# A change to a kernel

A Trainium2 kernel in raw Bass. Each change is traced through the code before it is run; then its result is given, and at the end why.

## The inputs

From the reference program:

~~~python
D_MODEL = 2048
BATCH = 1
SEQ = 512
DEPTH = 1
DEC_BATCH = 8
DEC_SEQ = 4
PAST_LEN = 4096
PAGE_SIZE = 128
MIX_WIDTH = D_MODEL
GROUP_WIDTH = MIX_WIDTH // 4
HEAD_DIM = 128
N_HEADS_GRP = GROUP_WIDTH // HEAD_DIM
CHUNK_A = 128
POOL_WINDOWS = (2, 4, 8, 16)
POOL_STATE = max(POOL_WINDOWS) - 1
MLSTM_CHUNK = 64
CONV_W = 3
D_FF = ((8 * D_MODEL // 3) + 127) // 128 * 128
N_MEM = 256
MEM_HEADS = 4
MEM_HEAD_DIM = 128
MEM_WIDTH = MEM_HEADS * MEM_HEAD_DIM
N_IN = 10 * GROUP_WIDTH + 2 * N_HEADS_GRP
EPS = 1e-6
kernel_name = 'hybrid_headgroup_decoder_step'
~~~

The reference program's inputs, by name, type and shape:

~~~text
x_prompt: float32 [1, 512, 2048]
x_sample: float32 [8, 4, 2048]
mem_prompt: float32 [1, 256, 2048]
state_pool: float32 [1, 8, 15, 512]
state_conv: float32 [1, 8, 2, 512]
state_mlstm_c: float32 [1, 8, 4, 128, 128]
state_mlstm_n: float32 [1, 8, 4, 128]
state_mlstm_m: float32 [1, 8, 4]
state_ffn_conv: float32 [1, 8, 2, 11008]
cache_mem_k: float32 [1, 8, 256, 4, 128]
cache_mem_v: float32 [1, 8, 256, 4, 128]
norm_mix: float32 [1, 2048]
w_in: float32 [1, 2048, 5128]
w_s: float32 [1, 4, 128, 128]
b_s: float32 [1, 4, 128]
w_pool: float32 [1, 4, 128, 128]
pool_scale: float32 [1, 512]
b_gate: float32 [1, 8]
mlstm_norm: float32 [1, 512]
w_dconv: float32 [1, 3, 512]
w_out: float32 [1, 2048, 2048]
mem_norm: float32 [1, 2048]
w_kv: float32 [1, 2048, 1024]
norm_cross: float32 [1, 2048]
w_q: float32 [1, 2048, 512]
w_o: float32 [1, 512, 2048]
norm_ffn: float32 [1, 2048]
w_up: float32 [1, 2048, 11008]
w_fconv: float32 [1, 3, 11008]
w_down: float32 [1, 5504, 2048]
final_norm: float32 [2048]
~~~

## The kernel

This version passes the check below. Parts that the changes do not touch are left out, as marked.

~~~python
from contextlib import ExitStack
import numpy as np
import concourse.bass as bass
from concourse import mybir
F32 = mybir.dt.float32
F32R = mybir.dt.float32r
ALU = mybir.AluOpType
ACT = mybir.ActivationFunctionType
AX = mybir.AxisListType
P = 128
D = 2048
KD = D // P
SEQ = 512
NB, NT = 8, 4
NS = NB * NT
T = SEQ + NS
TH = T // 2
H = 4
# ... lines 19 to 22 left out
JF = DFF // P
CH = SEQ // P
# ... lines 25 to 51 left out
C_ID, C_ONE, C_TRI = 0, P, 2 * P
C_STRI = 3 * P
C_BLK = C_STRI + NS
C_PF = C_BLK + NB
# ... lines 56 to 58 left out
N_CST = C_EPS + 2
V_MEM, V_MIX, V_CROSS, V_FFN, V_FIN = [KD * n for n in range(5)]
# ... lines 61 to 91 left out
        self.eng, self.sem, self.at = eng, sem, Index(0)
    def __call__(self, ins):
        ins.then_inc(self.sem, 1)
        self.at = self.at + 1
        self.eng.wait_ge(self.sem, self.at.value())
    def enter(self, reg, per, first=0):
        self.start, self.per = self.at.const, per
        self.at = Index(self.at.const - first * per, reg, per)
# ... lines 100 to 102 left out
        self.at = Index(self.start + times * self.per)
class Place:
    def __init__(self, at, spans):
        self.at, self.spans = at, [list(s) for s in spans]
    def take(self, name, shape, dt=F32):
        n = -(-int(np.prod(shape[1:])) * 4 // 32) * 32
        for s in self.spans:
            if s[1] - s[0] >= n:
                s[0] += n
                return self.at(name, s[0] - n, shape, dt)
        raise ValueError(f"no room for {name}")
def build(nc, ins, outs):
    ctx = ExitStack()
    with ctx:
# ... lines 117 to 119 left out
        def at(name, offset, shape, dt=F32):
            return nc.alloc_sbuf_tensor_at(name, shape, dt, offset=base + offset)
        ACT_B, UNIT_B = KD * T * 4, UB * P * 4
        R_X = 0
        R_AH = R_X + ACT_B
# ... lines 125 to 129 left out
        R_CST = R_WL + RING * UNIT_B
# ... lines 131 to 134 left out
        R_FREE = R_MKV + 2 * H * NM * 4
        R_END = (nc.sbuf_usable_end - base) // 32 * 32
# ... lines 137 to 153 left out
        cst = at("cst", R_CST, [P, N_CST])
# ... lines 155 to 163 left out
        mix = Place(at, [(R_X, R_AH), (R_FREE, R_END)])
        qkv = mix.take("qkv", [P, 3, T])
        rows = mix.take("rows", [P, 3, T])
        q_in = mix.take("q_in", [P, T])
        k_tok = mix.take("k_tok", [P, CH + 1, P])
        v_tok = mix.take("v_tok", [P, CH + 1, P + 1])
        q_sum = Place(at, [(R_SQA, R_MKV)])
        q_one = q_sum.take("q_one", [P, NB * NS])
        inter_t = q_sum.take("inter_t", [P, P])
        stack = q_sum.take("stack", [P, NS])
        dmat = mix.take("dmat", [P, CH, P])
        dmat_s = mix.take("dmat_s", [NS, NS])
        state = mix.take("state", [P, CH, P + 1])
        c_smp = mix.take("c_smp", [P, NB, P])
        n_smp = mix.take("n_smp", [P, H, NB])
        cols = mix.take("cols", [P, 2, CH + 1, H])
        nq = mix.take("nq", [P, NS])
        h_tmp = mix.take("h_tmp", [P, NS])
        va_t = mix.take("va_t", [P, T])
        va_tok = mix.take("va_tok", [P, CH + 1, P])
        bs_t = mix.take("bs_t", [P, T])
        ws_t = mix.take("ws_t", [P, P])
        wd_t = mix.take("wd_t", [NS, NS])
        wp_t = mix.take("wp_t", [P, P])
        pe1 = mix.take("pe1", [P, PEXT])
# ... lines 189 to 195 stand in the diff
        scan_s = [gt.take(f"scan_s{n}", [H, NB, 2 + NT]) for n in range(2)]
        f_row = gt.take("f_row", [H, T])
        b_row = gt.take("b_row", [H, T])
        a_row = gt.take("a_row", [H, T])
        m_row = gt.take("m_row", [H, T])
        w_row = gt.take("w_row", [H, T])
        r3 = gt.take("r3", [H, 3, T])
        m_prev = gt.take("m_prev", [H, CH])
        ms_in = gt.take("ms_in", [H, NB])
        q_t = at("q_t", R_FREE, [P, H, T])
        assert R_FREE + H * T * 4 <= R_END
        vc_t = at("vc_t", R_AH, [P, NB, MT, GW])
        assert NB * MT * GW * 4 + 2 * NB * NS * 4 <= ACT_B and MT * GW == H * NM
        R_O = R_AL + FREE_LO * T * 4
        o_hi = at("o_hi", R_O, [P, H, T], F32R)
        o_lo = at("o_lo", R_O + H * T * 4, [P, H, T], F32R)
        cross = Place(at, [(R_AL, R_O)])
        prob = [cross.take(f"prob{n}", [P, H, NM]) for n in range(2)]
        prob_t = [cross.take(f"prob_t{n}", [P, H * MT, P]) for n in range(2)]
        top = [cross.take(f"top{n}", [P, H]) for n in range(2)]
        neg_top = [cross.take(f"neg_top{n}", [P, H]) for n in range(2)]
# ... lines 217 to 232 left out
        ps_a = ctx.enter_context(nc.psum_tensor("ps_a", [P, 2, 512], F32))
        ps_b = ctx.enter_context(nc.psum_tensor("ps_b", [P, 2, 512], F32))
        b4, b5, b6, b7 = ps_a[:, 0, :], ps_a[:, 1, :], ps_b[:, 0, :], ps_b[:, 1, :]
# ... lines 236 to 273 left out
        g_cols = sem("g_cols")
# ... lines 275 to 284 left out
        k_copied = sem("k_copied")
        prods = sem("prods")
# ... lines 287 to 290 left out
        sums = sem("sums")
# ... lines 292 to 329 left out
        p_zero = sem("p_zero")
        s_padded = sem("s_padded")
        s_attended = sem("s_attended")
        s_copied = sem("s_copied")
        s_flipped = sem("s_flipped")
        s_hi_done = sem("s_hi_done")
        s_lo_done = sem("s_lo_done")
        fs_in = sem("fs_in")
        g_conv = sem("g_conv")
        g_silu = sem("g_silu")
        h_prod = sem("h_prod")
        h_hi_done = sem("h_hi_done")
        h_lo_done = sem("h_lo_done")
        gained = sem("gained")
        y_done = sem("y_done")
        y_out = sem("y_out")
        stored = sem("stored")
        dve_order = sem("dve_order")
        wall, x_d = ins["wall"], ins["x"]
        scratch = nc.dram_tensor("gate_rows", (H, 3, T), F32, kind="Internal").ap()
        K_MEM, K_MIX, K_Y, K_CROSS, K_FFN = [KD * n for n in range(5)]
        S_MIX, S_CROSS, S_FFN, S_FIN = range(4)
# ... lines 352 to 357 stand in the diff
            return ap.rearrange("p (a b) -> p a b", a=2)
        def out_view(o):
            q = o.mod(2)
            return ps_out[:, 2 * q:2 * q + 2, 0:TH]
        def out_bank(o, n):
            return ps_out[:, 2 * o.mod(2) + n, :]
        def memory_bank(o):
            return ps_a[:, o - 4, 0:NM] if o in (4, 5) else ps_out[:, o % 4, 0:NM]
        def split_place(n):
            if n.reg is None and n.const >= U_LDN + RING:
                return l_hi[:, n.const - U_LDN - RING, :], l_lo[:, n.const - U_LDN - RING, :]
            return w_hi[:, n.mod(RING), :], w_lo[:, n.mod(RING), :]
        def last_bank(i):
            return ps_out[:, (2 * (O_LDN % 2) + i) % 4, 0:TH]
        def half(ap, n):
            return ap[:, n * TH:(n + 1) * TH]
        def smp(ap, before):
            return ap[:, before + SEQ:before + SEQ + NB * (before + NT)].rearrange("p (b t) -> p b t", t=before + NT)
        def by_smp(ap):
            return ap.rearrange("p (b t) -> p b t", t=NT)
        def eps(n=P):
            return cst[0:n, C_EPS:C_EPS + 1]
        block = ctx.enter_context(nc.Block())
        @block.sync
        def _(sp):
# ... lines 383 to 393 left out
            sp.dma_start(cst[:, :], ins["cst"]).then_inc(cst_in, 16)
# ... lines 395 to 418 left out
        def _(pool):
# ... lines 420 to 423 left out
            def squares(group, n):
                if group:
                    pool.wait_ge(ssq, group)
                for k in range(KD):
# ... lines 428 to 431 left out
                    else:
                        pool.wait_ge(sq_added, c)
                        nc.gpsimd.tensor_tensor(sq_sum[:, 0:n], sq_sum[:, 0:n], sq_tmp[:, c % 2, 0:n],
                                                ALU.add).then_inc(sq_added, 1)
# ... lines 436 to 447 left out
            pool.wait_ge(g_cols, 2)
            pool.dma_start(n_smp[:, :, :], ins["n_smp"]).then_inc(smp_in, 16)
            def head_loads(h, i):
                pool.dma_start(rows[:, :, :], scratch[h].partition_broadcast(P)).then_inc(rows_in, 16)
                pool.dma_start(c_smp[:, :, :], ins["c_smp"][h]).then_inc(c_in, 16)
# ... lines 453 to 458 left out
                nc.gpsimd.tensor_tensor(ws_t[:, :], ws_t[:, :], cst[:, C_TRI:C_TRI + P],
                                        ALU.mult).then_inc(ws_ready, 1)
                nc.gpsimd.tensor_tensor(wd_t[:, :], wd_t[:, :], cst[0:NS, C_STRI:C_STRI + NS],
# ... lines 462 to 464 left out
            def head_stores(h, i, last=False):
# ... lines 466 to 473 left out
                pool.dma_start(outs["c_s"][h], c_smp[:, :, :]).then_inc(c_out, 16)
# ... lines 475 to 513 left out
            for n in range(2):
                for k in range(KD - n):
# ... lines 516 to 519 left out
                    else:
                        pool.wait_ge(sq_added, c)
                        nc.gpsimd.tensor_tensor(half(sq_sum, n), half(sq_sum, n), sq_tmp[:, c % 2, 0:TH],
                                                ALU.add).then_inc(sq_added, 1)
# ... lines 524 to 530 left out
        def _(act):
            def split_hi(n):
# ... lines 533 to 538 left out
                nc.scalar.activation(split_place(n)[0], w_raw[:, s, :], ACT.Copy).then_inc(hi_ready, 1)
# ... lines 540 to 547 left out
            def rms_root(group, dst, n=T):
                act.wait_ge(ssq, group + 1)
                nc.scalar.activation(halves(dst), ps_b[:, :, 0:n // 2], ACT.Sqrt, bias=eps(),
                                     scale=1.0 / D).then_inc(root, 1)
            def act_chunks(u, src, dst, gain=None, before={}):
                for k in range(KD):
# ... lines 554 to 557 left out
                    scale = 1.0 if gain is None else vec[:, gain + k:gain + k + 1]
                    nc.scalar.activation(dst[:, k, :], src[:, k, :], ACT.Copy, scale=scale).then_inc(act_hi, 1)
# ... lines 560 to 564 left out
            for k in range(KD):
# ... lines 566 to 569 left out
                nc.scalar.activation(m_hi[:, k, :], m_raw[:, k, :], ACT.Copy,
                                     scale=vec[:, V_MEM + k:V_MEM + k + 1]).then_inc(act_hi, 1)
# ... lines 572 to 576 left out
            for o in range(1, 8):
# ... lines 578 to 581 left out
                if o == 4:
                    act.wait_ge(cst_in, 16)
                    act.wait_ge(mem_ssq, 1)
                    nc.scalar.activation(rstd_m, ps_b[:, 0, 0:NM], ACT.Sqrt, bias=eps(),
                                         scale=1.0 / D).then_inc(mem_root, 1)
                for k in range(done, min(done + 3, KD) if o > 1 else 0):
                    if k % 4 == 0:
                        act.wait_ge(x_in[k // 4], 16)
                    nc.scalar.activation(a_hi[:, k, :], x_t[:, k, :], ACT.Copy,
                                         scale=vec[:, V_MIX + k:V_MIX + k + 1]).then_inc(act_hi, 1)
# ... lines 592 to 598 left out
            for m in range(MT):
                nc.scalar.activation(mv_t[:, m, :], ps_a[:, m, :], ACT.Copy).then_inc(mv_ready, 1)
# ... lines 601 to 603 left out
                    y = y_t[:, y_at("C", j), :]
                    nc.scalar.activation(y, y, ACT.Sigmoid).then_inc(o_gate, 1)
                else:
                    y = y_t[:, y_at("A", j - H), :]
                    nc.scalar.activation(y, y, ACT.Gelu_apprx_tanh).then_inc(u_act, 1)
            splits(Index(U_PRE))
            rms_root(S_MIX, rstd[:, :])
            act.wait_ge(f_ready, 1)
            nc.scalar.activation(m_row[:, :], f_row[:, :], ACT.Exp).then_inc(f_exp, 1)
            act.wait_ge(f_exp1, 1)
            nc.scalar.activation(w_row[:, :], m_row[:, :], ACT.Ln).then_inc(f_log, 1)
            for j in range(1, 5):
                splits(Index(U_PRE + 2 * j))
                o_or_u(j - 1)
            act.wait_ge(g_rows, 1)
            nc.scalar.activation(r3[:, 1, :], r3[:, 1, :], ACT.Exp, scale=-1.0).then_inc(g_exps, 1)
            nc.scalar.activation(r3[:, 2, :], w_row[:, :], ACT.Exp, scale=-1.0).then_inc(g_exps, 1)
            nc.scalar.activation(b_row[:, :], b_row[:, :], ACT.Exp).then_inc(g_exps, 1)
            for j in range(5, 8):
                splits(Index(U_PRE + 2 * j))
                o_or_u(j - 1)
            act.wait_ge(g_tr, 1)
# ... lines 626 to 632 stand in the diff
                def slot(j):
                    splits(Index(U_MIX + 2 * (j + PAN * h)))
                slot(0)
                slot(1)
                slot(2)
                slot(3)
                act.wait_ge(clamped, (i + 1).value())
                nc.scalar.activation(dmat[:, :, :], dmat[:, :, :], ACT.Exp).then_inc(decayed, 1)
                nc.scalar.activation(dmat_s[:, :], dmat_s[:, :], ACT.Exp).then_inc(decayed, 1)
                slot(4)
                act.wait_ge(tok_tr, (i + 1).value())
# ... lines 644 to 651 stand in the diff
                nc.scalar.activation(va_t[:, :], va_t[:, :], ACT.Gelu_apprx_tanh).then_inc(v_act, 1)
                slot(5)
                slot(6)
                act.wait_ge(h_ready, (i + 1).value())
                nc.scalar.activation(q_in[:, :], h_t, ACT.Square).then_inc(h_sq, 1)
                slot(7)
                act.wait_ge(va_tr, (i + 1).value())
                nc.scalar.activation(va_tok[:, 0:CH, :].rearrange("p c d -> p (c d)"), b4, ACT.Copy).then_inc(va_copied, 1)
                nc.scalar.activation(va_tok[0:NS, CH, :], b5[0:NS, 0:P], ACT.Copy).then_inc(va_copied, 1)
                nc.scalar.activation(q_in[:, 0:SEQ], b7, ACT.Sqrt, bias=eps(), scale=1.0 / P).then_inc(h_root, 1)
                nc.scalar.activation(q_in[:, SEQ:T], b6[:, 0:NS], ACT.Sqrt, bias=eps(), scale=1.0 / P).then_inc(h_root, 1)
            act.wait_ge(b_done, H - 1)
            act_chunks(U_OUT, y_t, a_hi, before={
                y_at("C", H - 1): lambda: act.wait_ge(c_done, H),
                y_at("D", H - 1): lambda: act.wait_ge(d_done, H),
                y_at("A", H - 1): lambda: act.wait_ge(a_done, H),
                y_at("B", H - 1): lambda: act.wait_ge(b_done, H)})
            def square_x(first, group, m):
                act.wait_ge(evacuated, (m + (first + 1)).value())
                c = m + group * KD
                act.wait_ge(sq_added, (c - 1).value())
# ... lines 673 to 687 left out
            def exps(i):
# ... lines 689 to 691 left out
                for h in range(H):
                    nc.scalar.activation(prob[i % 2][:, h, :], ps_score[i % 2][:, h // 2, h % 2 * NM:(h % 2 + 1) * NM],
                                         ACT.Exp, bias=neg_top[i % 2][:, h:h + 1], scale=SCALE,
                                         accum_out=p_sum[i % 2][:, h:h + 1]).then_inc(exped, 1)
            def exps_s():
                act.wait_ge(s_topped, 1)
                nc.scalar.activation(prob_s[:, :], ps_sscore, ACT.Exp, bias=s_neg[:, :], scale=SCALE,
                                     accum_out=s_sum[:, :]).then_inc(s_exped, 1)
            def turn_left(i):
# ... lines 701 to 703 left out
                nc.scalar.activation(prob_t[i % 2][:, 0:4, :], b6.rearrange("p (n t) -> p n t", n=4),
                                     ACT.Copy).then_inc(turn_a, 1)
            def out_hi(i):
                act.wait_ge(attended, i + 1)
                nc.scalar.activation(o_hi[:, :, P * i:P * i + P], ps_value[i % 2], ACT.Copy).then_inc(o_hi_done, 1)
# ... lines 709 to 719 left out
            nc.scalar.activation(o_tok[:, :], ps_svalue, ACT.Copy).then_inc(s_copied, 1)
# ... lines 721 to 724 left out
            nc.scalar.activation(o_hi[:, :, SEQ:T], ps_sflip.rearrange("p (h t) -> p h t", h=H), ACT.Copy)\
                .then_inc(s_hi_done, 1)
            for m in range(KD):
# ... lines 728 to 730 left out
                nc.scalar.activation(a_hi[:, m, :], x_t[:, m, :], ACT.Copy,
                                     scale=vec[:, V_FFN + m:V_FFN + m + 1]).then_inc(act_hi, 1)
            split_hi(Index(U_FFN + 2))
            split_hi(Index(U_FFN + 3))
            def hidden(u0, j, c, first):
# ... lines 736 to 743 left out
                nc.scalar.activation(h_hi[:, j, 0:SEQ], cv[0][:, 0:SEQ], ACT.Copy).then_inc(h_hi_done, 1)
                nc.scalar.activation(by_smp(h_hi[:, j, SEQ:T]), smp(cv[0], 2)[:, :, 0:NT], ACT.Copy).then_inc(h_hi_done, 1)
# ... lines 746 to 755 left out
            def final_root(n):
                act.wait_ge(ssq, S_FIN + n + 1)
                nc.scalar.activation(half(rstd, n), ps_b[:, n, 0:TH], ACT.Sqrt, bias=eps(), scale=1.0 / D).then_inc(root, 1)
            def final_square(i):
# ... lines 760 to 765 left out
                if n:
                    act.wait_ge(sq_done, c + 1)
                    nc.scalar.activation(x, x, ACT.Copy, scale=vec[:, V_FIN + m:V_FIN + m + 1]).then_inc(gained, 1)
# ... lines 769 to 779 left out
        def _(pe):
            def ident(n=P):
                return cst[0:n, C_ID:C_ID + n]
            def ones(n=P, m=P):
                return cst[0:n, C_ONE:C_ONE + m]
# ... lines 785 to 817 left out
            def sum_squares(group, n=T):
                pe.wait_ge(sq_added, (group + 1) * KD)
                for k in range(2):
                    m = nc.tensor.matmul(ps_b[:, k, 0:n // 2], ones(), sq_sum[:, k * n // 2:(k + 1) * n // 2],
                                         start=True, stop=True)
                m.then_inc(ssq, 1)
            def keep_warm(n):
                for _ in range(n):
                    nc.tensor.matmul(b4[:, 0:P], ident(), ones(), start=True, stop=True)
# ... lines 827 to 845 left out
            def memory_squares(first):
                for k in range(first, first + KD // 2):
                    pe.wait_ge(mem_sq, k + 1)
                    m = nc.tensor.matmul(ps_b[:, 0, 0:NM], ones(), m_sq[:, k, :], start=k == 0, stop=k == KD - 1)
                if first:
                    m.then_inc(mem_ssq, 1)
            pe.wait_ge(warm_in, 1)
            for _ in range(WARM_FIRST):
                nc.tensor.matmul(b4[:, 0:P], sq_tmp[:, 0, 0:P], sq_tmp[:, 0, P:2 * P], start=True, stop=True)
            memory_output(0, chunk_waits(K_MEM))
            memory_output(1)
            pe.wait_ge(cst_in, 16)
            memory_output(2, between=lambda: memory_squares(0))
            memory_output(3, between=lambda: memory_squares(KD // 2))
            for o in range(4, 8):
                memory_output(o)
            output(Index(O_GATE), Index(U_GATE), a_hi, a_lo, wait_chunk=chunk_waits(K_MIX))
            pe.wait_ge(evacuated, O_MEM + 8)
            for h in range(H):
                for m in range(MT):
                    t = nc.tensor.transpose(ps_a[:, m, P * h:P * h + P], vt_mem[:, h, P * m:P * m + P], ident())
            t.then_inc(mv_tr, 1)
            def gates_by_token():
# ... lines 869 to 878 stand in the diff
                    output(i.times(PAN) + (O_MIX + j), i.times(2 * PAN) + (U_MIX + 2 * j), a_hi, a_lo)
                slot(0)
                slot(1)
                slot(2)
                slot(3)
                pe.wait_ge(evacuated, (i.times(PAN) + O_MIX + 3).value())
                for c in range(CH):
                    nc.tensor.transpose(b4[:, P * c:P * c + P], qkv[:, 1, P * c:P * c + P], ident())
# ... lines 887 to 894 stand in the diff
                pe.wait_ge(prods, (i + 1).value())
                pe.wait_ge(c_in, (i + 1).times(16).value())
                for b in range(NB):
                    j = b % 4
                    m = nc.tensor.matmul(b5[NS * j:NS * j + NS, P:2 * P], q_one[:, NS * b:NS * b + NS], c_smp[:, b, :],
                                         start=b < 4, stop=b >= 4)
                m.then_inc(inter, 1)
                pe.wait_ge(k_copied, (i + 1).times(CH + 1).value())
                for c in range(CH):
# ... lines 904 to 913 stand in the diff
                pe.wait_ge(chained, (i.times(2) + 1).value())
                for c in range(CH):
                    m = nc.tensor.matmul(b4[:, P * c:P * c + P], v_tok[:, c, 0:P], dmat[:, c, :],
                                         start=True, stop=c == 0)
                    if c:
# ... lines 919 to 925 stand in the diff
                nc.tensor.matmul(b7, ones(), q_in[:, 0:SEQ], start=True, stop=True)
                nc.tensor.matmul(b6[:, 0:NS], ones(), q_in[:, SEQ:T], start=True, stop=True)
                pe.wait_ge(v_act, (i + 1).value())
                for c in range(CH):
                    nc.tensor.transpose(b4[:, P * c:P * c + P], va_t[:, P * c:P * c + P], ident())
                nc.tensor.transpose(b5[0:NS, 0:P], va_t[:, SEQ:T], ident()).then_inc(va_tr, 1)
                slot(7)
                pe.wait_ge(va_copied, (i + 1).times(2).value())
                pe.wait_ge(ws_ready, (i + 1).times(2).value())
                for c in range(CH):
                    nc.tensor.matmul(b4[:, P * c:P * c + P], va_tok[:, c, :], ws_t[:, :], start=True, stop=True)
                nc.tensor.matmul(b5[:, 0:NS], va_tok[0:NS, CH, :], wd_t[:, :], start=True, stop=True)
                pe.wait_ge(h_root, (i + 1).times(2).value())
                pe.wait_ge(pooled, (i + 1).value())
                pe.wait_ge(wp_in, (i + 1).times(16).value())
                nc.tensor.matmul(b6[:, 0:TH], wp_t[:, :], y_t[:, y_at("B", h), 0:TH], start=True, stop=True)
                nc.tensor.matmul(b7[:, 0:TH], wp_t[:, :], y_t[:, y_at("B", h), TH:T], start=True, stop=True).then_inc(mixed, 1)
            def token_squares():
                pe.wait_ge(mem_root, 1)
                sum_squares(S_MIX)
            for j in range(2 * H):
# ... lines 947 to 980 left out
            def turn_s():
                pe.wait_ge(s_normed, 1)
                for m in range(MT):
                    t = nc.tensor.transpose(ps_sturn[:, P * m:P * m + P], prob_s[:, P * m:P * m + P], ident())
# ... lines 985 to 993 left out
            def turn(i):
# ... lines 995 to 998 left out
                for h in range(H):
                    for m in range(MT):
                        n = h * MT + m
                        t = nc.tensor.transpose(ps_b[:, n // 4, n % 4 * P:n % 4 * P + P],
                                                prob[i % 2][:, h, P * m:P * m + P], ident())
# ... lines 1004 to 1036 left out
            nc.tensor.transpose(ps_sflip, o_tok[:, :], ident()).then_inc(s_flipped, 1)
# ... lines 1038 to 1110 left out
            def final_sum(n):
                pe.wait_ge(sq_added, (S_FIN + n + 1) * KD - n)
                m = nc.tensor.matmul(ps_b[:, n, 0:TH], ones(), half(sq_sum, n), start=True, stop=n == 0)
                if n:
                    c = (S_FIN + n + 1) * KD - 1
                    pe.wait_ge(sq_done, c + 1)
                    m = nc.tensor.matmul(ps_b[:, n, 0:TH], ones(), sq_tmp[:, c % 2, 0:TH], start=False, stop=True)
# ... lines 1118 to 1131 left out
        def _(dve):
            tt, ts, stt = nc.vector.tensor_tensor, nc.vector.tensor_scalar, nc.vector.scalar_tensor_tensor
            copy = nc.vector.tensor_copy
# ... lines 1135 to 1143 left out
            def chunk_lo(count, dst, src, hi, gain=None):
# ... lines 1145 to 1147 left out
                else:
                    stt(dst, src, vec[:, gain:gain + 1], hi, ALU.mult, ALU.subtract).then_inc(act_lo, 1)
# ... lines 1150 to 1165 left out
            def add_to_x(o, m):
                tt(halves(x_t[:, m, :]), out_view(o), halves(x_t[:, m, :]), ALU.add).then_inc(evacuated, 1)
            def conv3(dst, src, taps):
                n = CEXT - 2
                link(ts(dst[:, 0:n], src[:, 0:n], taps(0), None, ALU.mult))
                link(stt(dst[:, 0:n], src[:, 1:n + 1], taps(1), dst[:, 0:n], ALU.mult, ALU.add))
                return stt(dst[:, 0:n], src[:, 2:n + 2], taps(2), dst[:, 0:n], ALU.mult, ALU.add)
# ... lines 1173 to 1202 left out
            def token_square(k):
                c = S_MIX * KD + k
                dve.wait_ge(sq_done, c + 1)
                if k == 0:
                    copy(sq_sum[:, :], sq_tmp[:, c % 2, :]).then_inc(sq_added, 1)
                else:
                    dve.wait_ge(sq_added, c)
                    tt(sq_sum[:, :], sq_sum[:, :], sq_tmp[:, c % 2, :], ALU.add).then_inc(sq_added, 1)
# ... lines 1211 to 1219 left out
            def by_chunk(row):
                return row.rearrange("p (c t) -> p c t", t=P)
            SHIFTS_P, SHIFTS_S = [1 << n for n in range(7)], [1, 2]
            def gates_1():
# ... lines 1224 to 1229 left out
                link(ts(gate[:, :], gate[:, :], vec[:, V_BG:V_BG + 1], None, ALU.add))
                link(copy(b_row[:, :], gate[32:32 + H, :]))
                stt(f_row[:, :], b_row[:, :], -1.0, b_row[:, :], ALU.mult, ALU.min).then_inc(f_ready, 1)
                dve.wait_ge(f_exp, 1)
                ts(m_row[:, :], m_row[:, :], 1.0, None, ALU.add).then_inc(f_exp1, 1)
            def gates_2():
                dve.wait_ge(f_log, 1)
                lp, ls = scan_p[0][:, :, P // 2:], scan_s[0][:, :, 2:]
                stt(lp, by_chunk(b_row[:, 0:SEQ]), 0.0, by_chunk(w_row[:, 0:SEQ]), ALU.min, ALU.subtract)
                link(stt(ls, by_smp(b_row[:, SEQ:T]), 0.0, by_smp(w_row[:, SEQ:T]), ALU.min, ALU.subtract))
                bp = scan(scan_p, P // 2, SHIFTS_P, ALU.add)
                bs = scan(scan_s, 2, SHIFTS_S, ALU.add)
                copy(by_chunk(b_row[:, 0:SEQ]), bp)
                link(copy(by_smp(b_row[:, SEQ:T]), bs))
                link(tt(a_row[:, :], gate[0:H, :], b_row[:, :], ALU.subtract))
            def gates_3():
# ... lines 1246 to 1249 left out
                copy(scan_p[0][:, :, P // 2:], by_chunk(a_row[:, 0:SEQ]))
                link(copy(scan_s[0][:, :, 2:], by_smp(a_row[:, SEQ:T])))
# ... lines 1252 to 1254 left out
                for c in range(CH):
                    t1 = P * c + P
                    link(ts(m_row[:, P * c:t1], top_p[:, c, :], m_prev[:, c:c + 1], None, ALU.max))
                    if c < CH - 1:
                        link(tt(m_prev[:, c + 1:c + 2], b_row[:, t1 - 1:t1], m_row[:, t1 - 1:t1], ALU.add))
                dve.wait_ge(smp_in, 16)
                link(tt(by_smp(m_row[:, SEQ:T]), top_s, ms_in[:, :].unsqueeze(2).broadcast_to([H, NB, NT]), ALU.max))
            def gates_4():
                m_p, m_s = by_chunk(m_row[:, 0:SEQ]), by_smp(m_row[:, SEQ:T])
                ts(r3[:, 0, :], m_row[:, :], -1.0, None, ALU.mult)
                tt(by_chunk(r3[:, 1, 0:SEQ]), m_p, m_prev[:, :].unsqueeze(2).broadcast_to([H, CH, P]), ALU.subtract)
                tt(by_smp(r3[:, 1, SEQ:T]), m_s, ms_in[:, :].unsqueeze(2).broadcast_to([H, NB, NT]), ALU.subtract)
                link(tt(w_row[:, :], b_row[:, :], m_row[:, :], ALU.add))
                tt(by_chunk(b_row[:, 0:SEQ]), by_chunk(a_row[:, 0:SEQ]), m_p[:, :, P - 1:P].broadcast_to([H, CH, P]),
                   ALU.subtract)
                tt(by_smp(b_row[:, SEQ:T]), by_smp(a_row[:, SEQ:T]), m_s[:, :, NT - 1:NT].broadcast_to([H, NB, NT]),
# ... lines 1271 to 1285 left out
            dve.wait_ge(g_cols, 2)
# ... lines 1287 to 1290 left out
            def head(h, i, last=False):
# ... lines 1292 to 1295 left out
                def col(t, n):
                    return t[:, bass.ds(h + n, 1)]
                splits(u_(0))
                evac(o_(0), u_(0) + 1, qkv[:, 0, :])
                splits(u_(1))
                summed(u_(1) + 1)
                stt(halves(qkv[:, 1, :]), out_view(o_(1)), SCALE, halves(rstd[:, :]), ALU.mult, ALU.mult)\
                    .then_inc(evacuated, 1)
                splits(u_(2))
                evac(o_(2), u_(2) + 1, qkv[:, 2, :])
                dve.wait_ge(evacuated, (o_(2) + 1).value())
                dve.wait_ge(rows_in, (i + 1).times(16).value())
                link(tt(q_in[:, :], qkv[:, 0, :], rows[:, 1, :], ALU.mult))
                tt(by_smp(nq[:, :]), by_smp(q_in[:, SEQ:T]),
                   n_smp[:, h, :].unsqueeze(2).broadcast_to([P, NB, NT]), ALU.mult)
                far = (NB - 1) * (NS + NT)
                copy(q_one[:, 0:far].rearrange("p (b x) -> p b x", x=NS + NT)[:, :, 0:NT], by_smp(q_in[:, SEQ:T - NT]))
                copy(q_one[:, far:far + NT], q_in[:, T - NT:T])
                for c in range(CH):
                    ts(dmat[:, c, :], rows[:, 0, P * c:P * c + P], cols[:, 0, c, bass.ds(h, 1)], 0.0, ALU.add, ALU.min)
                ts(dmat_s[:, :], rows[0:NS, 0, SEQ:T], cols[0:NS, 0, CH, bass.ds(h, 1)], 0.0, ALU.add, ALU.min)\
                    .then_inc(clamped, 1)
                splits(u_(3))
                evac(o_(3), u_(3) + 1, va_t[:, :])
                splits(u_(4))
                dve.wait_ge(tok_tr, (i + 1).value())
                copy(v_tok[:, 0:CH, 0:P], b5.rearrange("p (c d) -> p c d", d=P))
                dve.wait_ge(decayed, (i + 1).times(2).value())
                link(tt(dmat[:, :, :].rearrange("p c t -> p (c t)"), b7, dmat[:, :, :].rearrange("p c t -> p (c t)"),
# ... lines 1325 to 1339 stand in the diff
                fac = [cst[:, bass.ds(h * 4 + (C_PF + k), 1)] for k in range(4)]
                y_b = y_t[:, y_at("B", h), :]
                t_p, t_s = qkv[:, 1, 0:PST + SEQ], rows[:, 0, 0:NB * (PST + NT)].rearrange("p (b t) -> p b t", b=NB)
                e_p, e_s = pe2[:, 0:PST + SEQ], smp(pe2, PST)
                link(stt(pe2[:, 1:PEXT], pe1[:, 0:PEXT - 1], fac[0], pe1[:, 1:PEXT], ALU.mult, ALU.add))
                stt(t_p[:, 3:], e_p[:, 1:PST + SEQ - 2], fac[1], e_p[:, 3:], ALU.mult, ALU.add)
                link(stt(t_s[:, :, 3:], e_s[:, :, 1:PST + NT - 2], fac[1], e_s[:, :, 3:], ALU.mult, ALU.add))
                stt(e_p[:, 7:], t_p[:, 3:PST + SEQ - 4], fac[2], t_p[:, 7:], ALU.mult, ALU.add)
                link(stt(e_s[:, :, 7:], t_s[:, :, 3:PST + NT - 4], fac[2], t_s[:, :, 7:], ALU.mult, ALU.add))
                stt(y_b[:, 0:SEQ], e_p[:, 7:PST + SEQ - 8], fac[3], e_p[:, PST:], ALU.mult, ALU.add)
                link(stt(by_smp(y_b[:, SEQ:T]), e_s[:, :, 7:PST + NT - 8], fac[3], e_s[:, :, PST:], ALU.mult, ALU.add))
                inv = cst[:, bass.ds(h * (PST + 1) + C_INV, PST)]
                link(tt(y_b[:, 0:PST], y_b[:, 0:PST], inv, ALU.mult))
                tt(y_b[:, 0:PST], y_b[:, 0:PST], pe1[:, PST:2 * PST], ALU.subtract)
                stt(y_b[:, PST:SEQ], y_b[:, PST:SEQ], col(cst, C_PW), pe1[:, 2 * PST:PST + SEQ], ALU.mult, ALU.subtract)
                stt(by_smp(y_b[:, SEQ:T]), by_smp(y_b[:, SEQ:T]), col(cst, C_PW), smp(pe1, PST)[:, :, PST:],
                    ALU.mult, ALU.subtract).then_inc(pooled, 1)
                splits(u_(5))
                dve.wait_ge(updates, (i + 1).value())
                link(copy(state[:, 0, :], update(0)))
                for c in range(1, CH):
                    dec = rows[:, 1, P * c + P - 1:P * c + P]
# ... lines 1362 to 1368 stand in the diff
                copy(den_t[:, 0:P], dmat[:, 0, :])
                for c in range(1, CH):
                    m = stt(den_t[:, P * c:P * c + P], q_in[:, P * c:P * c + P], state[:, c - 1, P:P + 1], dmat[:, c, :],
                            ALU.mult, ALU.add)
                m.then_inc(chained, 1)
                y_d = y_t[:, y_at("D", h), :]
                evac(o_(5), u_(5) + 1, y_d)
                splits(u_(6))
                dve.wait_ge(sums, (i + 1).value())
                stt(q_in[:, 0:SEQ], b7, -1.0, rows[:, 2, 0:SEQ], ALU.mult, ALU.max)
                link(stt(q_in[:, SEQ:T], b5[:, 64:64 + NS], -1.0, rows[:, 2, SEQ:T], ALU.mult, ALU.max))
                tt(q_in[:, 0:SEQ], b7, q_in[:, 0:SEQ], ALU.max)
                link(tt(q_in[:, SEQ:T], b5[:, 64:64 + NS], q_in[:, SEQ:T], ALU.max))
                link(nc.vector.reciprocal(q_in[:, :], q_in[:, :]))
                tt(h_t[:, 0:SEQ], b4, q_in[:, 0:SEQ], ALU.mult)
# ... lines 1384 to 1390 stand in the diff
                evac_ext(o_(6), u_(6) + 1, dx_e, 2)
                tt(dx_e[:, 2:2 + SEQ], dx_e[:, 2:2 + SEQ], y_d[:, 0:SEQ], ALU.mult)
                link(tt(smp(dx_e, 2)[:, :, 2:], smp(dx_e, 2)[:, :, 2:], by_smp(y_d[:, SEQ:T]), ALU.mult))
                link(conv3(dcv, dx_e, lambda k: vec[:, bass.ds(h * 3 + (V_DC + k), 1)]))
                splits(u_(7))
                y_c = y_t[:, y_at("C", h), :]
                dve.wait_ge(h_root, (i + 1).times(2).value())
                link(nc.vector.reciprocal(q_in[:, :], q_in[:, :]))
                link(tt(h_t, h_t, q_in[:, :], ALU.mult))
                stt(y_c, h_t, col(vec, V_MN), y_c, ALU.mult, ALU.mult).then_inc(c_done, 1)
                if last:
                    dve.wait_ge(b_done, H - 1)
                    for k in range(y_at("C", h) + 1):
                        if k == y_at("C", h):
                            dve.wait_ge(c_done, H)
                        mix_lo(k)
                evac(o_(7), u_(7) + 1, y_d)
                dve.wait_ge(evacuated, (o_(7) + 1).value())
                tt(y_d[:, 0:SEQ], y_d[:, 0:SEQ], dcv[:, 0:SEQ], ALU.mult)
                tt(by_smp(y_d[:, SEQ:T]), by_smp(y_d[:, SEQ:T]), smp(dcv, 2)[:, :, 0:NT], ALU.mult).then_inc(d_done, 1)
                dve.wait_ge(mixed, (i + 1).value())
                dve.wait_ge(a_in, (i + 1).times(48).value())
                y_a = y_t[:, y_at("A", h), :]
                tt(va_t[:, 0:SEQ], b4, bs_t[:, 0:SEQ], ALU.add)
                link(tt(h_tmp[:, :], b5[:, 0:NS], bs_t[:, SEQ:T], ALU.add))
                tt(y_a[:, 0:SEQ], va_t[:, 0:SEQ], y_a[:, 0:SEQ], ALU.mult)
                tt(y_a[:, SEQ:T], h_tmp[:, :], y_a[:, SEQ:T], ALU.mult).then_inc(a_done, 1)
                if last:
                    dve.wait_ge(d_done, H)
                    mix_lo(y_at("D", h))
                ts(halves(y_b), ps_b[:, :, 0:TH], col(vec, V_PS), None, ALU.mult).then_inc(b_done, 1)
# ... lines 1422 to 1427 stand in the diff
            dve.wait_ge(u_act, H)
            dve.wait_ge(o_gate, H)
            for h in range(H - 1):
                head(h, Index(h))
            head(H - 1, Index(H - 1), last=True)
            dve.wait_ge(b_done, H)
            mix_lo(y_at("B", H - 1))
            splits(Index(U_OUT))
            def out_proj(j, split=True):
                if split:
                    splits(j.times(2) + U_OUT)
                summed(j.times(2) + (U_OUT + 1))
                add_to_x(j + O_OUT, j.value())
            dve.wait_ge(x_back[0], 16)
            out_proj(Index(0), split=False)
            out_proj(Index(1))
            for n in range(1, 4):
                dve.wait_ge(x_back[n], 16)
            for m in range(2, KD - 2):
                out_proj(Index(m))
            out_proj(Index(KD - 2))
            splits(Index(U_OUT + 2 * (KD - 1)))
# ... lines 1450 to 1461 left out
            def tops(i):
                dve.wait_ge(scored, i + 1)
                link(nc.vector.tensor_reduce(top[i % 2][:, :], ps_score[i % 2].rearrange("p a (h m) -> p (a h) m", m=NM),
                                             AX.X, ALU.max))
                ts(neg_top[i % 2][:, :], top[i % 2][:, :], -SCALE, None, ALU.mult).then_inc(topped, 1)
            def over_sum(i):
                dve.wait_ge(exped, H * (i + 1))
                link(nc.vector.reciprocal(p_inv[i % 2][:, :], p_sum[i % 2][:, :]))
                tt(prob[i % 2][:, :, :], prob[i % 2][:, :, :], p_inv[i % 2][:, :].unsqueeze(2).broadcast_to([P, H, NM]),
# ... lines 1471 to 1474 left out
            for k in range(2):
                two = q_t[:, 2 * k:2 * k + 2, :]
                copy(q_pad[k][:, :, 0:far].rearrange("p h (b x) -> p h b x", x=NS + NT)[:, :, :, 0:NT],
                     two[:, :, SEQ:T - NT].rearrange("p h (b t) -> p h b t", t=NT))
                m = copy(q_pad[k][:, :, far:far + NT], two[:, :, T - NT:T])
            m.then_inc(pad_ready, 1)
            def turn_right(i):
# ... lines 1482 to 1484 left out
                copy(prob_t[i % 2][:, 4:8, :], b7.rearrange("p (n t) -> p n t", n=4)).then_inc(turn_v, 1)
# ... lines 1486 to 1493 left out
            link(nc.vector.tensor_reduce(s_top[:, :], ps_sscore, AX.X, ALU.max))
# ... lines 1495 to 1505 left out
            copy(p_pad[:, :, :].rearrange("p n (b x) -> p n b x", x=NS + NT)[:, :, :, 0:NT],
# ... lines 1507 to 1572 left out
            def final_norm(n, k):
                y = half(x_t[:, k, :], n)
                stt(y, y, vec[:, V_FIN + k:V_FIN + k + 1], half(rstd, n), ALU.mult, ALU.mult).then_inc(y_done, 1)
            normed_y = 0
            for i in range(2 * KD):
# ... lines 1578 to 1582 left out
                tt(x, last_bank(i), x, ALU.add).then_inc(evacuated, 1)
# ... lines 1584 to 1592 left out
            for k, end in Y_PARTS[1]:
                y = x_t[:, k:end, TH:T]
                tt(y, y, half(rstd, 1).unsqueeze(1).broadcast_to([P, end - k, TH]), ALU.mult).then_inc(y_done, end - k)
def weight_units(i):
    def cols(w, a):
# ... lines 1598 to 1603 left out
    at = 0
# ... lines 1605 to 1608 left out
    for n in range(8):
        put(panel(cols(i["w_kv"][0], P * n)))
# ... lines 1611 to 1614 left out
    for part in (6, 0):
        for h in range(H):
            put(panel(cols(w_in, part * GW + P * h)))
    for h in range(H):
        for part in (3, 4, 5, 1, 2, 8, 9, 7):
            put(panel(cols(w_in, part * GW + P * h)))
    w_out = i["w_out"][0].reshape(4, H, P, D)[["ABCD".index(x) for x in MIXERS]].swapaxes(0, 1).reshape(D, D)
    for m in range(KD):
        put(panel(cols(w_out, P * m)))
    for m in range(H):
        put(panel(cols(i["w_q"][0], P * m)))
    for m in range(0, KD, 2):
        put(panel(np.concatenate([cols(w_o, P * m), cols(w_o, P * m + P)])))
    for c0 in range(0, JF, GRP):
        n = min(GRP, JF - c0)
        for c in range(c0, c0 + n):
            put(panel(cols(w_up, P * c)))
            put(panel(cols(w_up, DFF + P * c)))
        rows = w_down[P * c0:P * (c0 + n)]
        if n == GRP:
            for m in range(KD):
                put(panel(cols(rows, P * m)))
        else:
            for m in range(0, KD, 2):
                two = np.concatenate([cols(rows, P * m), cols(rows, P * m + P)])
# ... lines 1640 to 1642 left out
def constants():
    c = np.zeros((P, N_CST), np.float32)
    c[:, C_ID:C_ID + P] = np.eye(P)
    c[:, C_ONE:C_ONE + P] = 1
    c[:, C_TRI:C_TRI + P] = np.triu(np.ones((P, P)))
    for b in range(NB):
        s = slice(NT * b, NT * b + NT)
        c[s, C_STRI + NT * b:C_STRI + NT * b + NT] = np.triu(np.ones((NT, NT)))
        c[s, C_BLK + b] = 1
# ... lines 1652 to 1665 left out
    for at, name in ((V_MEM, "mem_norm"), (V_MIX, "norm_mix"), (V_CROSS, "norm_cross"), (V_FFN, "norm_ffn")):
# ... lines 1667 to 1674 left out
def laid_out(i):
# ... lines 1676 to 1679 left out
    for b in range(NB):
        s = slice(NT * b, NT * b + NT)
# ... lines 1682 to 1685 left out
    pair = by_feature(up).reshape(P, 2, JF, NB, 2).transpose(0, 2, 1, 3, 4).reshape(P, 2 * JF, 2 * NB)
    taps = by_feature(i["w_fconv"][0]).reshape(P, 2, JF, 3).transpose(0, 2, 1, 3).reshape(P, 2 * JF, 3)
    heads = lambda a: a.reshape(NB, -1, H, P).transpose(2, 3, 0, 1)
    return {
# ... lines 1690 to 1692 left out
        "cst": constants(),
# ... lines 1694 to 1696 left out
        "c_smp": i["state_mlstm_c"][0].transpose(1, 3, 0, 2),
# ... lines 1698 to 1705 left out
        "ffn_st": pair,
# ... lines 1707 to 1743 left out
~~~

## The check

Each version is built for the chip and then run in the instruction-level simulator with its race detector on. The run must end, and the outputs must be finite and agree with the reference within bounds. A version can fail by a data race, a semaphore race, a deadlock, NaN or inf, wrong values, a read of memory that it has not written, or a refusal by the build. The simulator fills memory that was never written with NaN and refuses most reads of bytes that still belong to an earlier tile.

## Change 1, to the kernel above

~~~diff
--- before.py
+++ after.py
@@ -189,7 +189,10 @@
         pe2 = mix.take("pe2", [P, PEXT])
         dx_e, dcv = pe1[:, 0:CEXT], pe2[:, 0:CEXT]
         den_t, h_t = qkv[:, 1, 0:SEQ], qkv[:, 1, :]
-        vws = [qkv[:, 2, 0:4 * P], qkv[:, 0, 0:4 * P]]
+        vws = qkv[:, 2, 0:2 * P]
+        RT = P // NS
+        own_two = mix.take("own_two", [P, RT, 2])
+        own = mix.take("own", [P, 2])
         gt = Place(at, [(R_X + 3 * T * 4, R_AH)])
         gate = gt.take("gate", [P, T])
         scan_p = [gt.take(f"scan_p{n}", [H, CH, P // 2 + P]) for n in range(2)]
@@ -352,6 +355,8 @@
         def update(c):
             return b4[:, (P + 1) * c:(P + 1) * c + P + 1] if c < CH - 1 else b7[:, 0:P + 1]
         N_AT = P + 4
+        def pair(j):
+            return b6[:, 0:2 * P] if j % 2 == 0 else b5[:, 2 * P:4 * P]
         def y_at(mixer, h):
             return h * 4 + MIXERS.index(mixer)
         def halves(ap):
@@ -626,7 +631,7 @@
             act.wait_ge(rows_out, 32)
             by_tok = b4[:, 0:2 * (CH + 1) * H].rearrange("p (q c h) -> p q c h", q=2, h=H)
             nc.scalar.activation(cols[:, :, 0:CH, :], by_tok[:, :, 0:CH, :], ACT.Copy).then_inc(g_cols, 1)
-            nc.scalar.activation(cols[0:NS, :, CH, :], by_tok[0:NS, :, CH, :], ACT.Copy).then_inc(g_cols, 1)
+            nc.scalar.activation(cols[:, :, CH, :], by_tok[:, :, CH, :], ACT.Copy).then_inc(g_cols, 1)
             o_or_u(7)
             for h in range(H):
                 i = Index(h)
@@ -644,8 +649,8 @@
                 for c in range(CH):
                     nc.scalar.activation(k_tok[:, c, :], b4[:, P * c:P * c + P], ACT.Copy,
                                          scale=cols[:, 1, c, bass.ds(h, 1)]).then_inc(k_copied, 1)
-                nc.scalar.activation(k_tok[0:NS, CH, :], b6[0:NS, 0:P], ACT.Copy,
-                                     scale=cols[0:NS, 1, CH, bass.ds(h, 1)]).then_inc(k_copied, 1)
+                nc.scalar.activation(k_tok[:, CH, :], b6[:, 0:P], ACT.Copy,
+                                     scale=cols[:, 1, CH, bass.ds(h, 1)]).then_inc(k_copied, 1)
                 act.wait_ge(inter, (i + 1).value())
                 nc.scalar.activation(inter_t[:, :], b5[:, P:2 * P], ACT.Copy).then_inc(inter_in, 1)
                 act.wait_ge(evacuated, (i.times(PAN) + O_MIX + 4).value())
@@ -869,10 +874,12 @@
                 pe.wait_ge(g_exps, 3)
                 pe.wait_ge(mv_ready, MT)
                 for q, row in enumerate((a_row, b_row)):
-                    for c in range(CH + 1):
-                        r = P if c < CH else NS
+                    for c in range(CH):
                         n = (q * (CH + 1) + c) * H
-                        t = nc.tensor.transpose(b4[0:r, n:n + H], row[:, P * c:P * c + r], ident(H))
+                        nc.tensor.transpose(b4[:, n:n + H], row[:, P * c:P * c + P], ident(H))
+                    n = (q * (CH + 1) + CH) * H
+                    for j in range(RT):
+                        t = nc.tensor.matmul(b4[NS * j:NS * j + NS, n:n + H], row[:, SEQ:T], ident(H), start=True, stop=True)
                 t.then_inc(g_tr, 1)
             def head(h, i):
                 def slot(j):
@@ -887,8 +894,10 @@
                     nc.tensor.transpose(b5[:, P * c:P * c + P], qkv[:, 2, P * c:P * c + P], ident())
                     nc.tensor.matmul(b7[:, P * c:P * c + P], qkv[:, 1, P * c:P * c + P], qkv[:, 0, P * c:P * c + P],
                                      start=True, stop=True)
-                nc.tensor.transpose(b6[0:NS, 0:P], qkv[:, 1, SEQ:T], ident())
-                nc.tensor.transpose(b6[0:NS, P:2 * P], qkv[:, 2, SEQ:T], ident())
+                for j in range(RT):
+                    nc.tensor.matmul(b6[NS * j:NS * j + NS, 0:P], qkv[:, 1, SEQ:T], ident(), start=True, stop=True)
+                for j in range(RT):
+                    nc.tensor.matmul(b6[NS * j:NS * j + NS, P:2 * P], qkv[:, 2, SEQ:T], ident(), start=True, stop=True)
                 nc.tensor.matmul(b6[0:NS, 2 * P:2 * P + NS], qkv[:, 1, SEQ:T], qkv[:, 0, SEQ:T],
                                  start=True, stop=True).then_inc(tok_tr, 1)
                 slot(4)
@@ -904,10 +913,12 @@
                     nc.tensor.matmul(update(c), k_tok[:, c, :], v_tok[:, c, :], start=True, stop=True)
                 nc.tensor.matmul(b7[:, N_AT:N_AT + NB], k_tok[0:NS, CH, :], cst[0:NS, C_BLK:C_BLK + NB],
                                  start=True, stop=True)
-                nc.tensor.matmul(b6, k_tok[0:NS, CH, :], vws[0][0:NS, :], start=True, stop=True)
                 pe.wait_ge(inter_in, (i + 1).value())
-                nc.tensor.matmul(b5[:, 64:64 + NS], ones(NS), dmat_s[:, :], start=True, stop=False)
-                nc.tensor.matmul(b5[:, 64:64 + NS], ones(), nq[:, :], start=False, stop=True)
+                for j in range(2):
+                    r = slice(NS * j, NS * j + NS)
+                    nc.tensor.matmul(pair(j), k_tok[r, CH, :], vws[r, :], start=True, stop=True)
+                nc.tensor.matmul(b5[:, 64:64 + NS], ones(), nq[:, :], start=True, stop=False)
+                nc.tensor.matmul(b5[:, 64:64 + NS], ones(NS), dmat_s[:, :], start=False, stop=True)
                 nc.tensor.matmul(b5[:, 0:NS], inter_t[:, :], stack[:, :], start=True, stop=False)
                 nc.tensor.matmul(b5[:, 0:NS], v_tok[0:NS, CH, 0:P], dmat_s[:, :], start=False, stop=True).then_inc(updates, 1)
                 slot(5)
@@ -919,7 +930,10 @@
                         m = nc.tensor.matmul(b4[:, P * c:P * c + P], state[:, c - 1, 0:P], q_in[:, P * c:P * c + P],
                                              start=False, stop=True)
                 nc.tensor.matmul(b7, ones(), den_t, start=True, stop=True)
-                nc.tensor.matmul(b6, k_tok[0:NS, CH, :], vws[1][0:NS, :], start=True, stop=True).then_inc(sums, 1)
+                for j in range(2, RT):
+                    r = slice(NS * j, NS * j + NS)
+                    m = nc.tensor.matmul(pair(j), k_tok[r, CH, :], vws[r, :], start=True, stop=True)
+                m.then_inc(sums, 1)
                 slot(6)
                 pe.wait_ge(h_sq, (i + 1).value())
                 pe.wait_ge(chained, (i + 1).times(2).value())
@@ -1325,15 +1339,11 @@
                         ALU.mult))
                 tt(dmat[:, :, :], dmat[:, :, :], cst[:, C_TRI:C_TRI + P].unsqueeze(1).broadcast_to([P, CH, P]), ALU.mult)
                 dve.wait_ge(k_copied, (i + 1).times(CH + 1).value())
-                copy(v_tok[0:NS, CH, 0:P], b6[0:NS, P:2 * P])
+                copy(v_tok[:, CH, 0:P], b6[:, P:2 * P])
                 link(tt(dmat_s[:, :], b6[0:NS, 2 * P:2 * P + NS], dmat_s[:, :], ALU.mult))
                 tt(dmat_s[:, :], dmat_s[:, :], cst[0:NS, C_STRI:C_STRI + NS], ALU.mult)
-                for k in range(2):
-                    blk = cst[0:NS, C_BLK + 4 * k:C_BLK + 4 * k + 4]
-                    m = tt(vws[k][0:NS, :].rearrange("p (b d) -> p b d", d=P),
-                           v_tok[0:NS, CH, 0:P].unsqueeze(1).broadcast_to([NS, 4, P]),
-                           blk.unsqueeze(2).broadcast_to([NS, 4, P]), ALU.mult)
-                m.then_inc(prods, 1)
+                tt(vws.rearrange("p (b d) -> p b d", d=P), v_tok[:, CH, 0:P].unsqueeze(1).broadcast_to([P, 2, P]),
+                   own[:, :].unsqueeze(2).broadcast_to([P, 2, P]), ALU.mult).then_inc(prods, 1)
                 link(nc.vector.memset(pe1[:, 0:PST], 0.0))
                 evac_ext(o_(4), u_(4) + 1, pe1, PST)
                 dve.wait_ge(ext_in, (i + 1).times(16).value())
@@ -1362,7 +1372,7 @@
                     link(stt(state[:, c, :], state[:, c - 1, :], dec, update(c), ALU.mult, ALU.add))
                 for b in range(NB // 2):
                     dec = rows[:, 1, SEQ + NT * b + NT - 1:SEQ + NT * b + NT]
-                    stt(c_smp[:, b, :], c_smp[:, b, :], dec, b6[:, P * b:P * b + P], ALU.mult, ALU.add)
+                    stt(c_smp[:, b, :], c_smp[:, b, :], dec, pair(b // 2)[:, P * (b % 2):P * (b % 2) + P], ALU.mult, ALU.add)
                 n_new = n_smp[:, h, :]
                 link(tt(n_new, n_new, by_smp(rows[:, 1, SEQ:T])[:, :, NT - 1], ALU.mult))
                 tt(n_new, b7[:, N_AT:N_AT + NB], n_new, ALU.add)
@@ -1384,7 +1394,7 @@
                 tt(h_t[:, SEQ:T], b5[:, 0:NS], q_in[:, SEQ:T], ALU.mult).then_inc(h_ready, 1)
                 for b in range(NB // 2, NB):
                     dec = rows[:, 1, SEQ + NT * b + NT - 1:SEQ + NT * b + NT]
-                    m = stt(c_smp[:, b, :], c_smp[:, b, :], dec, b6[:, P * (b - 4):P * (b - 4) + P], ALU.mult, ALU.add)
+                    m = stt(c_smp[:, b, :], c_smp[:, b, :], dec, pair(b // 2)[:, P * (b % 2):P * (b % 2) + P], ALU.mult, ALU.add)
                 m.then_inc(chained, 1)
                 dve.wait_ge(conv_in, (i + 1).times(16).value())
                 link(nc.vector.memset(dx_e[:, 0:2], 0.0))
@@ -1422,6 +1432,10 @@
                 if last:
                     dve.wait_ge(a_done, H)
                     mix_lo(y_at("A", h))
+            link(nc.vector.tensor_reduce(own_two[:, :, :], cst[:, C_ID:C_ID + 40 * RT]
+                                         .rearrange("p (j x) -> p j x", x=40)[:, :, 0:2 * NT]
+                                         .rearrange("p j (s r) -> p j s r", r=NT), AX.X, ALU.add))
+            link(nc.vector.tensor_reduce(own[:, :], own_two[:, :, :].rearrange("p j s -> p s j"), AX.X, ALU.add))
             nc.vector.memset(v_tok[:, 0:CH, P:P + 1], 1.0)
             link(nc.vector.memset(q_one[:, :], 0.0))
             nc.vector.tensor_reduce(stack[:, :], cst[:, C_ID:C_ID + P].rearrange("p (j t) -> p t j", t=NS), AX.X, ALU.add)
~~~

### Trace

1. The hunks, in order.
 - `vws` shrinks to `qkv[:, 2, 0:2 * P]`. `RT = P // NS` = 4. New tiles `own_two` [P,4,2] and `own` [P,2] come from `mix`.
 - `pair(j)` is b6[0:256] for even j and b5[256:512] for odd j.
 - ACT evacuates `cols[..., CH, :]` on 128 partitions.
 - ACT evacuates `k_tok[:, CH, :]` on 128 partitions.
 - The PE gate step writes the sample columns four times, at partitions 32j.
 - The PE writes sample k and v four times into b6.
 - The PE runs `pair(0)` and `pair(1)` before the reordered b5 sums.
 - The PE runs `pair(2)` and `pair(3)` before `sums`.
 - DVE builds `v_tok` on 128 partitions and a single `vws` product.
 - Two DVE loops read `pair(b // 2)`.
 - DVE builds `own` before the heads.

2. Is `own` the right mask? `cst[:, 0:160]` is viewed as (j x) with x=40 and cut to 0:8, which gives columns 0-7, 40-47, 80-87 and 120-127. All lie inside the identity (0-127), so the ones block is never touched. Row p=32j+t has a one in group s when t is in 8j+4s to 8j+4s+3, which is sample 2j+s. For j=3, s=1 the columns are 124-127, rows 124-127, t=28-31, sample 7. Summing over j keeps one nonzero per owned row. The mask is right.

3. Where do the new tiles land, and is the place free? First span: ACT_B = 16·544·4 = 34816 bytes. `qkv` through `va_tok` take 34016. `bs_t` (2176) does not fit there and goes to the second span. `ws_t` reaches 34528 and `wd_t` 34656, while `wp_t`, `pe1` and `pe2` go to the second span. `own_two` takes 32 bytes to 34688, `own` 32 to 34720, within 34816. The `gt` tiles begin at 6528 and hold 2176+6144+384+10880+6528+64 = 26176, ending at 32704, so they do not overlap. The bytes did belong to the last chunk of `x_t`. `dve.wait_ge(g_cols, 2)` precedes the writes. ACT's `a_hi` copies of x precede `g_cols` on its queue, and DVE's own `token_square` waits cover the squares. The reload behind `x_back` sits in left-out lines, so its wait cannot be read; the last `own` read is in head 3 before `prods`, well ahead of that head's end.

4. Is `own` ordered on DVE? VectorE's drain does not make a read-after-write safe, as the Trainium skill's VectorE page warns. Both reductions are wrapped in `link(...)`, which waits on `dve_order` after each one. `cst` has arrived, since `g_cols` follows PE work with `ident(H)`. The links sit outside `head`, and no link was removed inside it.

5. Gate columns. Each `nc.tensor.matmul(b4[NS * j:NS * j + NS, n:n + H], row[:, SEQ:T], ident(H), ...)` has K=4, M=32, N=4 and gives row.T on partitions 32j to 32j+31. At q=0, n=16; at q=1, n=36. `P * c` at c=4 was 512 = SEQ, so the source is the same. Does `start=True` damage neighbours in b4? It clears bits, not data, and nothing there accumulates afterwards. All 128 partitions of both column groups are written before `t.then_inc(g_tr, 1)`, and matmuls finish in program order. ACT's wider read therefore sees written bytes.

6. Sample tokens in b6. The first loop writes b6[32j:32j+32, 0:128] for j=0..3, the second 128:256. With M=32 and K=128, the output partition sets the column tile; `b5[NS * j:NS * j + NS, P:2 * P]` already uses 0 to 96. Quadrants 1-3 are newly written at this point; could an earlier reader remain? Their last user is the previous head's `ts(halves(y_b), ps_b[:, :, 0:TH], ...)`. It precedes this head's evacuations on DVE, and the PE waits `evacuated` to O_MIX+3. That closes it.

7. Evacuating b6. ACT reads b6[:, 0:P] after `tok_tr`. DVE waits `k_copied` at (i+1)·5 before `copy(v_tok[:, CH, 0:P], b6[:, P:2 * P])`, so the two engines do not meet in b6. The scale `cols[:, 1, CH, ...]` is full height from step 5. `vws` reads `v_tok` after the `link` on `dmat_s`, which is later on the in-order DVE queue than the copy. It overwrites `qkv[:, 2, 0:256]`, whose PE readers ended at `tok_tr`.

8. First pair group. `pe.wait_ge(inter_in, ...)` now stands before the pairs, so ACT's read of b5[128:256] has ended before `pair(1)` writes b5[256:512]. DVE's copy of b5 into `v_tok` precedes `prods`. For j=1, lhsT `k_tok[32:64, 4, :]` and rhs `vws[32:64, :]` give [128, 256]: samples 2 and 3. j=3 starts at partition 96, which the TensorE page lists among 0/32/64/96.

9. Do different row tiles share a bank at once? Two row tiles of one tiling mode writing one bank and 32-partition quadrant together collide. `pair(0)` (rows 0-31) goes to b6 and `pair(1)` (rows 32-63) to b5. The next b5 write is `ones(), nq`, a 128-row matmul overlapping rows 32-63. Only then comes `ones(NS)` on rows 0-31. The reorder therefore keeps a full-array matmul between row tile 1 and row tile 0 in b5. The preceding `N_AT` matmul is in b7. Later, `pair(2)` (64-95) is in b6 and `pair(3)` (96-127) in b5. Between `v_tok[0:NS, ...]` in b5 and `pair(3)` lie slot(5) and full matmuls on b4 and b7.

10. Accumulation bits in b5. `pair(1)` opens and closes; `b5[:, 64:96]` opens with `nq`, accumulates `dmat_s` and closes; only then does `b5[:, 0:32]` open. `pair(3)` clears bits after both groups ended. The swapped sum order changes rounding only.

11. DVE readers. After `updates`, b=0,1 read b6[0:128] and [128:256]; b=2,3 read b5[256:384] and [384:512]. These precede `m.then_inc(chained, 1)`, and the PE waits `chained` at 2i+1 before `pair(2)` and `pair(3)`. b=4..7 are read after `sums`. The final `m.then_inc(chained, 1)` gives 2(i+1), awaited before b7, b6 and then b5 are rewritten. Does the PE write b5 while DVE reads the sums there? Only slot(6) runs in that interval, on the output banks.

12. Lifetime of `vws` and `k_tok` up to `sums`: no printed write touches `qkv[:, 2]` before the next head's `evac`, after DVE waited `sums`. ACT rewrites `k_tok` only after the next `tok_tr`, later on the PE queue. The dropped `qkv[:, 0]` half needs nothing.

13. Weighing: no fault was found. The riskiest new accesses are the row-tiled pairs sharing b5 with the sums. They are closed by the `ones(), nq` matmul moved first, and by the `inter_in` wait standing ahead of `pair(1)`. What remains is the left-out `x_back` wait and a builder rule on partition 96 as an operand start. The forecast is a pass.

Verdict before the run: it passes the check (chance of passing: 86 in 100).

### Result

The version failed with a data race.

~~~text
PsumBankConflict: PSUM bank conflict (core 0): PE WRITE(ps_a) and the earlier PE WRITE(ps_a) both use PSUM bank 5, partitions 0-31, and nothing orders them: the earlier instruction is PE instruction #1815 and engine PE is only synchronized with PE instructions through #1808. PSUM collision: two Tensor Engine matmuls from different row tiles (stationary operands at SBUF partitions 32 and 0, tiling mode 32x128) write the same PSUM bank quadrant (partitions 0-127 and 0-127) without ordering. The PE array runs different row tiles of one tiling mode concurrently; on trn2 this is NRT error 1004 (PSUM_COLLISION) at 4 or more fp32 columns per matmul and silently wrong sums at 1-2 columns.
Prior Instruction I-4612 :  PE Matmult out=[dt.float32@ps_a_set+768:[[1024, 128], [1, 256]]] in=[dt.float32@qkv_73_set+53312:[[1632, 32], [1, 256]], dt.float32@k_tok_76_set+20992:[[640, 32], [1, 128]]] start_tensor_calc=True stop_tensor_calc=True tile_size=(32, 128) tile_position=(32, 0) 
Current Instruction I-4614 :  PE Matmult out=[dt.float32@ps_a_set+576:[[1024, 128], [1, 32]]] in=[dt.float32@dmat_s_82_set:[[32, 32], [1, 32]], dt.float32@cst_65_set+128:[[510, 32], [1, 128]]] start_tensor_calc=False stop_tensor_calc=True tile_size=(32, 128) tile_position=(0, 0) 
~~~

## Trying a fix

The message pairs two TensorE writes in bank 5. The prior, I-4612, is `pair(1)`: rows 32-63 of `k_tok` and `vws`, offset 768, which is b5[256:512]. The current, I-4614, is `ones(NS)` with `dmat_s` on row tile 0, offset 576, b5[64:96]. Only the full-height `nq` matmul stands between them, and queue order does not order different row tiles; PE is synchronized only through #1808, short of #1815. The change's `pair` line put odd j in b5. The later `v_tok[0:NS, CH, 0:P]` matmul has the same slip. A repair can give each bank one row tile between waits. Swapping the banks puts `pair(0)`, row tile 0, beside those sums and `pair(1)` alone in b6, mending both without another semaphore.

~~~diff
--- before.py
+++ after.py
@@ -357,5 +357,5 @@
         N_AT = P + 4
         def pair(j):
-            return b6[:, 0:2 * P] if j % 2 == 0 else b5[:, 2 * P:4 * P]
+            return b5[:, 2 * P:4 * P] if j % 2 == 0 else b6[:, 0:2 * P]
         def y_at(mixer, h):
             return h * 4 + MIXERS.index(mixer)
~~~

Before `updates`, b5 now takes only row tile 0 and full-height writes, and b6 only row tile 32. `pair(2)` and `pair(3)` follow PE's wait on `chained`, which DVE raises after `updates`. The `inter_in` and `prods` waits cover both banks, and both DVE loops read through `pair`, so values and space stay put. The risk is a fault the first one hid, perhaps the reload behind `x_back`; a pass is likely. Chance of passing: 90 in 100.

The patched version passed the check.

The pass confirms that with the banks in `pair` swapped the detector finds no unordered row tiles, and values agree; the version was not run on a chip. It cures the fault, gives up no part of the change and adds no wait. The forecast's "b6 only row tile 32" is false: before `updates`, b6 also takes the full-height matmuls of the sample tokens.

## Why change 1 failed

The Trainium skill's PSUM page gives the deciding rule: different row tiles may not access one bank at the same time, and software has to synchronize them. Disjoint columns do not help. Before the change, the narrow matmuls that the head puts into b5 and b6 all had their stationary rows at partition 0. On a chip, overlapping row tiles raise error 1004 at these widths; whether these two would overlap was not run.

The trace in hindsight. Step 9 met the exact pair and closed it wrongly: "The reorder therefore keeps a full-array matmul between row tile 1 and row tile 0 in b5." It assumed that an intervening 128-row matmul orders two row tiles, while the PSUM page leaves the synchronization to software. The nearest wait, `inter_in`, precedes both matmuls, so the printed code showed that no wait lies between them.

The same step gave a wrong reason for `pair(3)`, "slot(5) and full matmuls". What orders it after the b5 sums is the `chained` wait, since DVE increments `chained` only after waiting on `updates`.

Step 13 repeated the closure as "closed by the `ones(), nq` matmul moved first". Its `inter_in` half holds only for ACT's read of b5. The byte totals of step 3 recount correctly. In the patched version, that `nq` matmul still stands between narrow matmuls in b5, but they are all of row tile 0.

To carry over. When a change splits a matmul into row tiles, list for each PSUM bank the stationary start partitions of all narrow matmuls between two waits. Two different row tiles of one tiling mode that write the same 32-partition quadrant of one bank need a wait or an explicit drain between them, and a full-array matmul in between is not accepted in its place.
